# A change to a kernel

A Trainium2 kernel in Tile for eight cores. Each change is traced through the code before it is run; then its result is given, and at the end why.

## The inputs

From the reference program:

~~~python
D_MODEL = 2048
BATCH = 1
SEQ = 256
DEPTH = 2
N_META = 16
ATTN_HEADS = 16
ATTN_HEAD_DIM = 64
ATTN_WIDTH = ATTN_HEADS * ATTN_HEAD_DIM
Q_BLOCK = 128
CONV_WIDTH = D_MODEL - ATTN_WIDTH
CONV_K = 3
PROJ_WIDTH = 3 * ATTN_WIDTH + ATTN_HEADS + 3 * CONV_WIDTH
S5_GROUP = 16
S5_GROUPS = D_MODEL // S5_GROUP
S5_STATE = 64
S5_MIN_DECAY = 1e-4
S5_DT_MIN = 1e-3
S5_DT_MAX = 1e-1
FFN_HIDDEN = int(math.ceil(8 * D_MODEL / 3 / 256) * 256)
NORM_EPS = 1e-6
N_EVEN = (DEPTH + 1) // 2
N_ODD = DEPTH // 2
kernel_name = "fox_shortconv_s5_hybrid_trunk"
~~~

The reference program's inputs, by name, type and shape, before any split over the cores:

~~~text
x: bfloat16 [1, 256, 2048]
meta_tokens: bfloat16 [16, 2048]
norm_g: bfloat16 [2, 4, 2048]
ab_w_in: bfloat16 [1, 2048, 6160]
ab_b_f: bfloat16 [1, 16]
ab_conv_w: bfloat16 [1, 3, 1024]
ab_conv_b: bfloat16 [1, 1024]
ab_w_o: bfloat16 [1, 2048, 2048]
s5_a_re: bfloat16 [1, 128, 64]
s5_a_im: bfloat16 [1, 128, 64]
s5_log_step: bfloat16 [1, 128]
s5_b_re: bfloat16 [1, 128, 64, 16]
s5_b_im: bfloat16 [1, 128, 64, 16]
s5_c_re: bfloat16 [1, 128, 16, 64]
s5_c_im: bfloat16 [1, 128, 16, 64]
s5_d: bfloat16 [1, 2048]
s5_w_glu1: bfloat16 [1, 2048, 2048]
s5_w_glu2: bfloat16 [1, 2048, 2048]
ffn_w_gate: bfloat16 [2, 2048, 5632]
ffn_w_up: bfloat16 [2, 2048, 5632]
ffn_w_down: bfloat16 [2, 5632, 2048]
~~~

## The kernel

This version passes the check below. Parts that the changes do not touch are left out, as marked.

~~~python
import numpy as np
from concourse import mybir, bass
from concourse.masks import make_identity
AF = mybir.ActivationFunctionType
ALU = mybir.AluOpType
AX = mybir.AxisListType
BF = mybir.dt.bfloat16
F32 = mybir.dt.float32
AXES = ("core_a", "core_b", "hbm")
L = 272
LR = 256
NCH = 34
# ... lines 13 to 50 left out
def kernel(tc, ins, outs):
    nc = tc.nc
    V, S, P, T, SY = nc.vector, nc.scalar, nc.gpsimd, nc.tensor, nc.sync
    GROUP = [list(range(8))]
    out = outs[0]
    def tt(eng, o, a, b, op):
        return eng.tensor_tensor(out=o, in0=a, in1=b, op=op)
    def mul(eng, o, a, b):
        return tt(eng, o, a, b, ALU.mult)
    def add(eng, o, a, b):
        return tt(eng, o, a, b, ALU.add)
    def sub(eng, o, a, b):
        return tt(eng, o, a, b, ALU.subtract)
    def ts(eng, o, a, s1, op0, s2=None, op1=None):
        if op1 is None:
            return eng.tensor_scalar(out=o, in0=a, scalar1=s1, scalar2=None, op0=op0)
        return eng.tensor_scalar(out=o, in0=a, scalar1=s1, scalar2=s2, op0=op0, op1=op1)
    def stt(o, a, s, b, op0, op1):
        return V.scalar_tensor_tensor(out=o, in0=a, scalar=s, in1=b, op0=op0, op1=op1)
    def act(o, a, f, **kw):
        return S.activation(out=o, in_=a, func=f, **kw)
    import contextlib
    stack = contextlib.ExitStack()
    with stack:
        cp = stack.enter_context(tc.sbuf_pool(name="const", bufs=1))
# ... lines 76 to 78 left out
        ap_ = stack.enter_context(tc.sbuf_pool(name="acts", bufs=1))
        def big(tag, name, shape, dt=BF):
            return ap_.tile(shape, dt, name=name, tag="big" + tag, bufs=1)
        def f2(name, shape=None, dt=F32):
            return ap_.tile(shape or [128, 2, L], dt, name=name, tag="f2", bufs=5)
        def f1(name, shape=None, dt=F32):
            return ap_.tile(shape or [128, L], dt, name=name, tag="f1", bufs=13)
        def hb(name, shape=None, dt=BF):
            return ap_.tile(shape or [128, L], dt, name=name, tag="hb", bufs=8)
        def c1(name, shape, dt=F32):
            return ap_.tile(shape, dt, name=name, tag="c1", bufs=6)
# ... lines 90 to 92 left out
        def msc(name, dt=F32):
            return pp.tile([128, 512 if dt == F32 else 1024], dt, name=name, tag="ms", bufs=2)
        stack.enter_context(tc.manual_schedule())
        wj = cp.tile([128, 512], BF, name="wj")
        def warm(n):
            ps = msc("warm")
            for _ in range(n):
                T.matmul(ps[:, :], lhsT=wj[:, 0:128], rhs=wj[:, :], start=True, stop=True)
        V.memset(wj[:], 0.0)
        pid = nc.partition_id()
        chain = []
        SYNC = mybir.DependencyInfo(mybir.DependencyClass.Sync, mybir.DependencyReason.DATA)
        def ld(out, in_, w=3):
            i = SY.dma_start(out=out, in_=in_)
            if len(chain) >= w:
# ... lines 108 to 114 stand in the diff
        junk = xj[:, 1, :]
        x = ins["x"][0]
        glt = cp.tile([128, 128], BF, name="glt")
        SY.dma_start(out=xt[2][0:16, :], in_=x[240:256, :])
        SY.dma_start(out=xt[0][0:16, :], in_=ins["meta_tokens"][:, :])
        SY.dma_start(out=xt[0][16:128, :], in_=x[0:112, :])
        SY.dma_start(out=glt[:], in_=ins["norm_g"].rearrange("l n (k p) -> (l n k) p", p=128))
        SY.dma_start(out=xt[1][:, :], in_=x[112:240, :])
# ... lines 123 to 130 left out
        nvec = cst[:, 266:308]
        wi = ins["ab_w_in"][0].rearrange("(k p) c -> p k c", p=128)
        wfg = cp.tile([128, 16, 2], BF, name="wfg")
        w8 = [dp.tile([128, 16, 256], BF, name=f"win{i}", offset=8192 * i) for i in range(3)]
        colb = {"q": 0, "k": 1024, "v": 2048, "gc": 3072 + 16 + 1024, "xc": 3072 + 16 + 2048, "gb": 3072 + 16}
        slot = {"q": (0, 0), "k": (0, 1), "v": (1, 0), "gc": (1, 1), "xc": (2, 0), "gb": (2, 1)}
# ... lines 137 to 144 stand in the diff
        SY.dma_start(out=s5ab[0:8, :], in_=ins["s5_a_re"][0].rearrange("(q r) p -> q (r p)", r=2))
        SY.dma_start(out=s5ab[8:16, :], in_=ins["s5_a_im"][0].rearrange("(q r) p -> q (r p)", r=2))
        lsb = cp.tile([128, 8], BF, name="lsb")
        lsv = ins["s5_log_step"].rearrange("o (q r) -> r o q", r=2)
        for r in range(2):
            SY.dma_start(out=lsb[64 * r:64 * r + 64, :], in_=lsv[r].broadcast_to([64, 8]))
        load_in("k")
        SY.dma_start(out=cst[:], in_=ctab[:, :])
        for n in ("v", "gc", "xc"):
            load_in(n)
        cwc = cp.tile([128, 4], BF, name="cwc")
# ... lines 156 to 161 stand in the diff
            ld(out=wo[:, 4 * h:4 * h + 4], in_=wov[:, 4 * h:4 * h + 4])
        bw = cp.tile([128, 2, 8, 16], BF, name="bw")
        for ri, n in enumerate(("s5_b_re", "s5_b_im")):
            bv = ins[n][0].rearrange("(q r) p h -> r p q h", r=2)
            for r in range(2):
                SY.dma_start(out=bw[64 * r:64 * r + 64, ri], in_=bv[r])
        cw_in = cp.tile([128, 2, 2, 64], BF, name="cw_in")
        for ri, n in enumerate(("s5_c_re", "s5_c_im")):
            SY.dma_start(out=cw_in[:, ri], in_=ins[n][0].rearrange("(t g) h p -> (g h) t p", t=2))
        dcol = cp.tile([128, 2], BF, name="dcol")
        SY.dma_start(out=dcol[:], in_=ins["s5_d"][0].rearrange("(t p) -> p t", p=128))
        g13b = cp.tile([128, 256], BF, name="g13b")
        def load_ffn(l):
            wgu = wp.tile([128, 16, 1408], BF, name=f"wgu{l}", tag="wgu")
            gv = ins["ffn_w_gate"][l].rearrange("(k p) c -> p k c", p=128)
# ... lines 177 to 192 left out
        wgu0, wd0 = load_ffn(0)
        ld(out=selst[:], in_=etab[:, :, :])
        identb = cp.tile([128, 128], BF, name="identb")
        make_identity(nc, identb[:])
        identf = cp.tile([128, 128], F32, name="identf")
        P.tensor_copy(out=identf[:], in_=identb[:])
        onesf = cp.tile([128, 128], F32, name="onesf")
# ... lines 200 to 217 left out
        MAGIC = 12582912.0
        P1, P2 = 6.28125, 0.0019350051879882812
        P3 = float(2 * np.pi - P1 - P2)
        def s5_a():
            abp = msc("abp", BF)
            T.transpose(abp[:, 0:16], s5ab[:], identb[0:16, 0:16])
            ab = cp.tile([128, 2, 8], F32, name="ab")
            S.copy(out=ab[:].rearrange("p a b -> p (a b)"), in_=abp[:, 0:16])
            lam = t8("lam")
            ts(P, lam[:], ab[:, 0], -1e-4, ALU.min)
            dl = t8("dl")
            act(dl[:], lsb[:], AF.Exp)
            x1, ang = t8("x1"), t8("ang")
            mul(P, x1[:], lam[:], dl[:])
            mul(P, ang[:], ab[:, 1], dl[:])
            em, po, mk, xs, kq, rg = [t8(n) for n in ("em", "po", "mk", "xs", "kq", "rg")]
            act(em[:], x1[:], AF.Exp)
            ts(P, kq[:], ang[:], float(1.0 / (2 * np.pi)), ALU.mult)
            ts(P, kq[:], kq[:], MAGIC, ALU.add)
            ts(P, kq[:], kq[:], -MAGIC, ALU.add)
            for c in (P1, P2, P3):
                ts(P, rg[:], kq[:], -c, ALU.mult)
                add(P, ang[:], ang[:], rg[:])
            ts(P, ang[:], ang[:], 3.1415925, ALU.min, -3.1415925, ALU.max)
# ... lines 242 to 247 stand in the diff
            for d in (7, 6, 5, 4, 3, 2):
                mul(P, po[:], po[:], xs[:])
                ts(P, po[:], po[:], 1.0 / d, ALU.mult, 1.0, ALU.add)
            mul(P, po[:], po[:], xs[:])
            ts(P, mk[:], x1[:], -0.35, ALU.is_ge)
# ... lines 253 to 270 stand in the diff
            act(tab[:, 1], at[:], AF.Sin)
            act(sh[:], at[:, 1], AF.Sin, scale=0.5)
            act(at[:], at[:], AF.Abs)
            act(tab[:, 0], at[:], AF.Sin, scale=-1.0, bias=hpi[:])
            S.preload_act_table_set(LNEXP)
            return ab, lam, em, mn, tab, sh
        def s5_small(ab, lam, em, mn, tab, sh):
            pw = cp.tile([128, 2, 9, 8], F32, name="pw")
            for r in range(2):
                mul(V, pw[:, r], mn[:], tab[:, r, 0:9])
            cm1, nr, den, t1, cr, ci, dn2 = [t8(n) for n in ("cm1", "nr", "den", "t1", "cr", "ci", "dn2")]
            ni = pw[:, 1, 1]
            stt(cm1[:], sh[:], -2.0, sh[:], ALU.mult, ALU.mult)
            mul(V, nr[:], em[:], tab[:, 0, 1])
            mul(V, den[:], lam[:], lam[:])
            mul(V, t1[:], ab[:, 1], ab[:, 1])
            add(V, nr[:], nr[:], cm1[:])
            add(V, den[:], den[:], t1[:])
            mul(V, cr[:], nr[:], lam[:])
            mul(V, t1[:], ni, ab[:, 1])
            V.reciprocal(out=dn2[:], in_=den[:])
            mul(V, ci[:], ni, lam[:])
            add(V, cr[:], cr[:], t1[:])
            mul(V, t1[:], nr[:], ab[:, 1])
            mul(V, cr[:], cr[:], dn2[:])
            sub(V, ci[:], ci[:], t1[:])
            mul(V, ci[:], ci[:], dn2[:])
            bb = cp.tile([128, 2, 8, 16], F32, name="bb")
            tb = cp.tile([128, 2, 8, 16], F32, name="tb")
            crb = cr[:].unsqueeze(2).to_broadcast([128, 8, 16])
            cib = ci[:].unsqueeze(2).to_broadcast([128, 8, 16])
            mul(V, bb[:, 0], bw[:, 0], crb)
            mul(V, tb[:, 0], bw[:, 1], cib)
            mul(V, bb[:, 1], bw[:, 1], crb)
            sub(V, bb[:, 0], bb[:, 0], tb[:, 0])
            mul(V, tb[:, 1], bw[:, 0], cib)
            add(V, bb[:, 1], bb[:, 1], tb[:, 1])
            MD = cp.tile([128, 2, 8, 33], F32, name="MD")
            V.tensor_copy(out=MD[:], in_=mn[:, 8].unsqueeze(1).unsqueeze(3).to_broadcast([128, 2, 8, 33]))
            V.memset(MD[:, :, :, 0:1], 0.0)
            CT = cp.tile([128, 2, 8, 16], F32, name="CT")
            cps = msc("cps", BF)
            for ri in range(2):
                for tt_ in range(2):
                    T.transpose(cps[0:64, (ri * 2 + tt_) * 128:(ri * 2 + tt_ + 1) * 128], cw_in[:, ri, tt_, :], identb[:])
            cpv = cps[0:64, 0:512].rearrange("p (a q r h) -> p a q r h", a=2, q=8, r=2)
            for r in range(2):
                for ri in range(2):
                    S.copy(out=CT[64 * r:64 * r + 64, ri], in_=cpv[:, ri, :, r, :])
            RT = [tab[:, r, 9:42, :].rearrange("p c q -> p q c") for r in range(2)]
            return bb, pw, CT, RT, MD
# ... lines 322 to 326 left out
        rcx = cp.tile([128, 3], F32, name="rcx")
        act(rcx[:], ssx[:], AF.Ln, scale=1.0 / 2048.0, bias=epsc[:])
        act(rcx[:], rcx[:], AF.Exp, scale=-0.5)
        warm(14)
        G = cp.tile([128, 8, 16], F32, name="G")
        Go = cp.tile([128, 8, 2], F32, name="Go")
# ... lines 333 to 339 stand in the diff
                k = kk + j
                for i, n in ((0, 128), (1, 128), (2, 16)):
# ... lines 342 to 348 stand in the diff
                T.matmul(ps[:m, 0:L], lhsT=w[:, k, c0:c0 + m], rhs=u0[:, k, :], start=(k == 0), stop=(k == 15))
            return ps
        def wsl(n):
            i, h = slot[n]
            return w8[i], h * 128
# ... lines 354 to 368 stand in the diff
        negc3 = hb("negc3", [66, L])
        P.memset(negc3[:], 0.0)
        P.memset(sel[:], 0.0)
# ... lines 372 to 394 stand in the diff
        nmid = hb("nmid", [2, L])
        V.tensor_copy(out=negc3[0:2, :], in_=negc[:])
        sub(V, mnz[:], negc[:], negc3[0:2, :])
# ... lines 398 to 410 stand in the diff
        gg = cp.tile([128, 2, 2], F32, name="gg")
        mul(V, gg[:, 0, :], Go[:, 1, :], Go[:, 2, :])
        mul(V, gg[:, 1, :], Go[:, 5, :], Go[:, 6, :])
        QT = ((0, 128), (128, 128), (256, 16))
# ... lines 415 to 419 left out
        for qt, (q0, qn) in enumerate(QT):
            kn = q0 + qn
            for hh in range(2):
                b0 = 64 * hh
                sv = sview(qt, hh)
# ... lines 425 to 430 stand in the diff
            nm = c1("nm", [128, 2])
            sm = c1("sm", [128, 2])
            pe = ap_.tile([128, 2, L], BF, name=f"pe{qt}", tag="f1", bufs=13)
            for hh in range(2):
                V.tensor_reduce(out=nm[:qn, hh:hh + 1], in_=sview(qt, hh), axis=AX.X, op=ALU.max, negate=True)
            for hh in range(2):
                act(pe[:qn, hh, :kn], sview(qt, hh), AF.Exp, bias=nm[:qn, hh:hh + 1], accum_out=sm[:qn, hh:hh + 1])
            pes.append((pe, sm))
        vtp = msc("vtp", BF)
        for i, n in ((0, 128), (1, 128), (2, 16)):
            T.transpose(vtp[:n, i * 128:(i + 1) * 128], vT[:, i * 128:i * 128 + n], identb[:])
        vtok = ap_.tile([128, 3, 128], BF, name="vtok")
        S.copy(out=vtok[:, 0:2, :].rearrange("p a b -> p (a b)"), in_=vtp[:, 0:256])
        S.copy(out=vtok[0:16, 2, :], in_=vtp[0:16, 256:384])
        for pe, sm in pes:
            qn = QT[pes.index((pe, sm))][1]
            kn = sum(QT[pes.index((pe, sm))])
# ... lines 448 to 453 stand in the diff
            pe = pes[qt][0]
            tps = msc("tps", BF)
            tv = tps[:, 0:2 * (qt + 1) * qn].rearrange("p (h b q) -> p h b q", h=2, b=qt + 1)
            for hh in range(2):
                for kb in range(qt + 1):
                    kbn = min(128, kn - kb * 128)
                    T.transpose(tv[:kbn, hh, kb, :], pe[:qn, hh, kb * 128:kb * 128 + kbn], identb[:qn, :qn])
# ... lines 461 to 464 left out
        oT = hb("oT")
        ops = acc("ops")
        for hh in range(2):
            b0 = 64 * hh
# ... lines 469 to 483 stand in the diff
        ts(V, cv[:], zc[:, 0:L], cwf[:, 0:1], ALU.mult, cwf[:, 3:4], ALU.add)
        stt(cv[:], zc[:, 1:L + 1], cwf[:, 1:2], cv[:], ALU.mult, ALU.add)
        stt(cv[:], zc[:, 2:L + 2], cwf[:, 2:3], cv[:], ALU.mult, ALU.add)
        mul(V, cv[:], cv[:], r0b[:])
        ps = proj(*wsl("gb"), 128, "gbps")
        cT = hb("cT")
        mul(V, cT[:], ps[:, 0:L], cv[:])
        agA = ap_.tile([128, 16, L], BF, name="agA")
        agM = ap_.tile([128, 8, 2, L], BF, name="agM")
        agH0 = hp.tile([128, 44, L], BF, name="agH0", offset=0)
        agS = [ap_.tile([24, L], F32, name=f"agS{i}") for i in range(5)]
        agF = ap_.tile([128, 8, 2], F32, name="agF")
        def fl3(a):
            return a.rearrange("p a b c -> p a (b c)")
        def rstd_from(ps_ap, n, name, hcopy=None):
            r = f1(name)
            ln = f1("ln")
            act(ln[:, 0:n], ps_ap, AF.Ln, bias=epsc[:])
            if hcopy is not None:
                act(hcopy[:, 0:n], ln[:, 0:n], AF.Exp, scale=-0.5)
            act(r[:, 0:n], ln[:, 0:n], AF.Exp, scale=-0.5)
            return r
        def colsum(srcs, n, name):
            st = pp.tile([1, 512], F32, name=name, tag="ms", bufs=2)
            for i, s in enumerate(srcs):
                T.matmul(st[0:1, 0:n], lhsT=onesb[:], rhs=s, start=(i == 0), stop=(i == len(srcs) - 1))
            sb = f1("stsb", [1, L])
            V.tensor_copy(out=sb[0:1, 0:n], in_=st[0:1, 0:n])
            return sb
        def bcast_sum(ag, n, name):
            ps = pp.tile([128, 512], F32, name=name, tag="ms", bufs=2)
            T.matmul(ps[:, 0:n], lhsT=invd[:], rhs=ag[0:8, 0:n], start=True, stop=True)
# ... lines 516 to 522 stand in the diff
            for t in range(2):
# ... lines 524 to 532 stand in the diff
                extra()
            cc.wait_inc(sems[1], i1, acquire=[agsA[0:8, 0:n]])
            rp = bcast_sum(agsA, n, pre + "rp")
            r1h = hb(pre + "r1h")
            r1 = rstd_from(rp[:, 0:n], n, "r1", r1h)
            cc.wait_inc(sems[0], i0, acquire=[agm[:, :, 0, 0:n]])
            cc.wait_inc(sems[2], i2, acquire=[agm[:, :, 1, 0:n]])
            u2 = big("C" if gi == 0 else "D", pre + "u2", [128, 16, L])
            u2v = u2[:, :, 0:n].rearrange("p (r t) f -> p r t f", t=2)
            for t, ra, re in ((0, 0, 2), (0, 2, 5), (0, 5, 8), (1, 0, 4), (1, 4, 8)):
                rb = r1h[:, 0:n].unsqueeze(1).to_broadcast([128, re - ra, n])
                mul(V, u2v[:, ra:re, t, :], agm[:, ra:re, t, 0:n], rb)
                add(V, u2v[:, ra:re, t, :], u2v[:, ra:re, t, :], base_u(ra, re, t))
            h1 = f2(pre + "h1")
            rb = r1[:, 0:n].unsqueeze(1).to_broadcast([128, 2, n])
            mul(V, h1[:, :, 0:n], mg[:, :, 0:n], rb)
# ... lines 549 to 569 stand in the diff
                    m, ga, ua, rr = 64, gp[0:64, 0:n], gp[64:128, 0:n], r2[64:128, 0:n]
                g1 = f1("g1")
                u1 = f1("u1")
                mul(V, g1[:m, 0:n], ga, r2[:m, 0:n])
                act(g1[:m, 0:n], g1[:m, 0:n], AF.Silu)
                mul(V, u1[:m, 0:n], ua, rr)
                hd = hb("hd")
                mul(V, hd[:m, 0:n], g1[:m, 0:n], u1[:m, 0:n])
                if t < 5:
                    dst = agH[:, 8 * t:8 * t + 8, 0:n]
                    incs.append((ag_send(cc, dst, hd[:, 0:n], sems[t], "R p f -> S p R f"), dst))
                else:
# ... lines 582 to 611 stand in the diff
            def vh(a, r, n, h):
                return a[:, r, 4 * h:4 * h + 4].unsqueeze(1).to_broadcast([128, n, 4, 16])
            E = V
            bbp = cp.tile([128, 2, 8, 32], BF, name="bbp")
            for r in range(2):
                ts(E, bbp[:, :, :, 16 * r:16 * r + 16], bb[:], padm[:, r:r + 1], ALU.mult)
            for src, n, dst in ((bb, 8, WT), (CT, 9, GD)):
                for ri in range(2):
                    for h in range(2):
                        hs = slice(4 * h, 4 * h + 4)
                        ta = f2("ta", [128, 9, 4, 16])
                        tb2 = f2("tb2", [128, 9, 4, 16])
                        mul(E, ta[:, 0:n], pwh(0, n, h), vh(src, ri, n, h))
                        mul(E, tb2[:, 0:n], pwh(1, n, h), vh(src, 1 - ri, n, h))
                        if dst is WT:
                            wa, wb = [a[:, 0:n].rearrange("p n q h -> p (n q) h").unsqueeze(2).to_broadcast([128, 32, 2, 16]) for a in (ta, tb2)]
                            tt(E, WT[:, ri, h].rearrange("p n q r h -> p (n q) r h"), wa, wb, ALU.add if ri else ALU.subtract)
                        elif ri == 0:
                            sub(E, dst[:, ri, :, hs, :], ta[:, 0:n], tb2[:, 0:n])
                        else:
                            stt(fl3(dst[:, ri, :, hs, :]), fl3(ta[:, 0:n]), -1.0, fl3(tb2[:, 0:n]), ALU.mult, ALU.subtract)
                        yield
            CW = big("A", "CW", [128, 2, 8, 8, 32])
            for ri in range(2):
# ... lines 636 to 642 stand in the diff
                    for dh in range(2):
                        wps = msc("wps", BF)
                        for d in range(4):
# ... lines 646 to 652 stand in the diff
                    q = tt_ * 4 + qq
                    for ri in range(2):
                        T.matmul(kps[32 * qq:32 * qq + 32, 0:128], lhsT=bbp[:, ri, q, :], rhs=GD[:, ri, 0:8, q, :],
                                 start=(ri == 0), stop=(ri == 1), tile_position=(0, 32 * qq))
                kv = kps[:, 0:128].rearrange("p (d h) -> p d h", d=8).unsqueeze(2).to_broadcast([128, 8, 8, 16])
                mv = maskg.unsqueeze(1).unsqueeze(3).to_broadcast([128, 8, 8, 16])
                mul(V, KB[:, tt_], kv, mv)
                k0 = KB[:, tt_, 0].rearrange("p a b -> p (a b)")
                dcf = c1("dcf", [128, 1])
                V.tensor_copy(out=dcf[:], in_=dcol[:, tt_:tt_ + 1])
# ... lines 663 to 675 stand in the diff
                for _ in range(n):
                    next(gen, None)
            cc.wait_inc(sm_[1], i1, acquire=[agA[:, 0:8, :]])
            mp = [acc(f"mp{t}") for t in range(2)]
            for k in range(8):
                for t in range(2):
                    T.matmul(mp[t][:, 0:L], lhsT=wo[:, k, 128 * t:128 * t + 128], rhs=agA[:, k, :], start=(k == 0), stop=False)
            cc.wait_inc(sm_[0], i0, acquire=[agA[:, 8:16, :]])
            for t in range(2):
                for k in range(8, 16):
# ... lines 686 to 696 stand in the diff
                    T.matmul(fp[t][:, 0:L], lhsT=wd0[:, k, 128 * t:128 * t + 128], rhs=agH0[:, k, :], start=(k == 0), stop=(k == 43))
                if k % 3 == 2:
                    step()
            for _ in gen:
                pass
            CW, WTT, KB = s5res
            glu = []
            for n in ("s5_w_glu1", "s5_w_glu2"):
                w = hp.tile([128, 16, 256], BF, name=n, offset=8192 * len(glu))
                gv = ins[n][0].rearrange("(k p) c -> p k c", p=128)
# ... lines 707 to 709 left out
            wgu1, wd1 = load_ffn(1)
# ... lines 711 to 726 left out
            i3 = ag_send(cc, agS[2][:], s3[:], sm_[6], "R p f -> S (R p) f")
            cc.wait_inc(sm_[6], i3, acquire=[agS[2][:]])
# ... lines 729 to 732 left out
            s6 = f1("s6")
            mul(V, s6[:], sps3[2][:, 0:L], r5[:])
            stt(s6[:], sps3[1][:, 0:L], 2.0, s6[:], ALU.mult, ALU.add)
            mul(V, s6[:], s6[:], r5[:])
            add(V, s6[:], s6[:], shh[:])
            r6 = rstd_from(s6[:], L, "r6")
            h2 = f2("h2")
            r5b = r5[:].unsqueeze(1).to_broadcast([128, 2, L])
            mul(V, h2[:], fg[:], r5b)
            add(V, h2[:], h2[:], h1[:])
            u6 = f1("u6", [128, 2, L], BF)
            for t in range(2):
                stt(u6[:, t, :], h2[:, t, :], Go[:, 4, t:t + 1], r6[:], ALU.mult, ALU.mult)
            h2g = f1("h2g", [128, 2, LR], BF)
# ... lines 747 to 753 stand in the diff
        S.preload_act_table_set("gelu_apprx_tanh_and_others")
        u6v = u6[:].rearrange("p t (c j) -> p t c j", j=8)
        spq = [acc(f"sq{i}") for i in range(4)]
        spv = [a[:, 0:136].rearrange("p (r t c) -> p r t c", r=2, t=2) for a in spq]
        for t_ in range(2):
            for ri in range(2):
                for j in range(8):
                    for qq in range(4):
                        T.matmul(spv[qq][:, ri, t_, :], lhsT=WTT[32 * qq:32 * qq + 32, t_, ri, 7 - j, :],
# ... lines 763 to 780 left out
        V.tensor_tensor_scan(out=fl(zz[:]), data0=fl(MD[:]), data1=fl(vv[:]), initial=0.0, op0=ALU.mult, op1=ALU.add)
# ... lines 782 to 799 left out
        sm_ = cc.sems
        i0 = ag_send(cc, agG[:, :, 0, :], gl[:, 0, :], sm_[0], "R p f -> S p R f")
        i5 = ag_send(cc, agG[:, :, 1, :], gl[:, 1, :], sm_[6], "R p f -> S p R f")
        cc.wait_inc(sm_[0], i0, acquire=[agG[:, :, 0, :]])
        zp = [[acc(f"zp{w}{t}") for t in range(2)] for w in range(2)]
        m1 = f2("m1", [128, 2, LR])
        for k in KORD[:8]:
            for t in range(2):
                for w in range(2):
                    T.matmul(zp[w][t][:, 0:LR], lhsT=glu[w][:, k, 128 * t:128 * t + 128], rhs=agA[:, k, 0:LR], start=(k == 0), stop=False)
        cc.wait_inc(sm_[6], i5, acquire=[agG[:, :, 1, :]])
        for t in range(2):
            for w in (1, 0):
                for k in KORD[8:]:
                    T.matmul(zp[w][t][:, 0:LR], lhsT=glu[w][:, k, 128 * t:128 * t + 128], rhs=agA[:, k, 0:LR], start=False, stop=(k == 15))
            sg = f1("sg", [128, LR])
            act(sg[:], zp[1][t][:, 0:LR], AF.Exp, scale=-1.0)
            ts(V, sg[:], sg[:], 1.0, ALU.add)
            V.reciprocal(out=sg[:], in_=sg[:])
            mul(V, m1[:, t, :], zp[0][t][:, 0:LR], sg[:])
# ... lines 820 to 831 stand in the diff
            for tt_ in range(2):
                for t in range(2):
                    T.transpose(h3p[:, tt_ * 256 + t * 128: tt_ * 256 + (t + 1) * 128], h3b[:, t, tt_ * 128:(tt_ + 1) * 128], identb[:])
            h3t = f1("h3t", [128, 2, 256], BF)
            V.tensor_copy(out=h3t[:].rearrange("p a b -> p (a b)"), in_=h3p[:, 0:512])
            fq = [acc(f"fq{t}") for t in range(2)]
            for k in range(44):
                for t in range(2):
                    T.matmul(fq[t][:, 0:256], lhsT=agH1[:, k, 128 * t:128 * t + 128], rhs=wd1[:, k, :], start=(k == 0), stop=(k == 43))
        agO = agA[:].rearrange("p a b -> p (a b)")[:, 0:4096].rearrange("p (t r f) -> p t r f", t=2, r=8)
        agX = agR[:].rearrange("p r t f -> p (r t f)").rearrange("p (t r f) -> p t r f", t=2, r=8)
        with tc.collective(replica_groups=GROUP, shared_outs=[agA[:], agR[:], agF[:]], sems=3) as cc:
            sm_ = cc.sems
            i0 = ag_send(cc, agX, h3t[:], sm_[0], "R p t f -> S p t R f")
# ... lines 846 to 852 left out
            i2 = ag_send(cc, agO, fo[:], sm_[2], "R p t f -> S p t R f")
            cc.wait_inc(sm_[0], i0, acquire=[agR[:]])
            cc.wait_inc(sm_[1], i1, acquire=[agF[:]])
            cc.wait_inc(sm_[2], i2, acquire=[agA[:]])
# ... lines 857 to 866 left out
~~~

## The check

Each version is built for the chip and then run in the instruction-level simulator with its race detector on. The run must end, and the outputs must be finite and agree with the reference within bounds. A version can fail by a data race, a semaphore race, a deadlock, NaN or inf, wrong values, a read of memory that it has not written, or a refusal by the build. The simulator fills memory that was never written with NaN and refuses most reads of bytes that still belong to an earlier tile. Tile gives a tile its slot at its first write; tiles of one tag take their slots in the order in which the code first writes them, while other ready work may be reordered; a deadlock over slots is found when the kernel is built.

## Change 1, to the kernel above

~~~diff
--- before.py
+++ after.py
@@ -108,7 +108,6 @@
                 tc.add_manual_dep(i.ins, chain[-w].ins.name, SYNC, reason="bounded loads")
             chain.append(i)
         x01 = big("A", "x01", [128, 2, 2048])
-        xT = big("D", "xT", [128, 16, L])
         u0 = big("C", "u0", [128, 16, L])
         xj = big("B", "xj", [128, 2, 2048])
         xt = [x01[:, 0, :], x01[:, 1, :], xj[:, 0, :]]
@@ -137,8 +136,8 @@
         def load_in(n):
             i, h = slot[n]
             SY.dma_start(out=w8[i][:, :, h * 128:(h + 1) * 128], in_=wi[:, :, bass.ds(pid * 128 + colb[n], 128)])
+        SY.dma_start(out=wfg[:], in_=wi[:, :, bass.ds(pid * 2 + 3072, 2)])
         load_in("q")
-        SY.dma_start(out=wfg[:], in_=wi[:, :, bass.ds(pid * 2 + 3072, 2)])
         bfc = cp.tile([2, 1], BF, name="bfc")
         SY.dma_start(out=bfc[:], in_=ins["ab_b_f"].rearrange("o h -> h o"))
         s5ab = cp.tile([16, 128], BF, name="s5ab")
@@ -156,6 +155,12 @@
         SY.dma_start(out=cwc[:, 0:3], in_=ins["ab_conv_w"][0].rearrange("j c -> c j"))
         SY.dma_start(out=cwc[:, 3:4], in_=ins["ab_conv_b"].rearrange("o c -> c o"))
         load_in("gb")
+        xo = ap_.tile([128, 3, 256], BF, name="xo", tag="KB", bufs=1)
+        oc = bass.ds(pid * 256, 256)
+        SY.dma_start(out=xo[0:16, 0], in_=ins["meta_tokens"][:, oc])
+        SY.dma_start(out=xo[16:128, 0], in_=x[0:112, oc])
+        SY.dma_start(out=xo[:, 1], in_=x[112:240, oc])
+        SY.dma_start(out=xo[0:16, 2], in_=x[240:256, oc])
         wo = big("A", "wo", [128, 16, 256])
         wov = ins["ab_w_o"][0].rearrange("(k p) c -> p k c", p=128)
         for h in range(4):
@@ -242,6 +247,8 @@
             mn = cp.tile([128, 9, 8], F32, name="mn")
             mul(P, mn[:], nvec[:, 0:9].unsqueeze(2).to_broadcast([128, 9, 8]), x1[:].unsqueeze(1).to_broadcast([128, 9, 8]))
             act(mn[:], mn[:], AF.Exp)
+            return ab, lam, em, ang, mn, x1, po, mk, xs
+        def s5_po(x1, po, mk, xs, em):
             ts(P, em[:], em[:], -1.0, ALU.add)
             ts(P, xs[:], x1[:], -0.4, ALU.max)
             ts(P, po[:], xs[:], 1.0 / 8, ALU.mult, 1.0, ALU.add)
@@ -253,18 +260,20 @@
             sub(P, po[:], po[:], em[:])
             mul(P, po[:], po[:], mk[:])
             add(P, em[:], em[:], po[:])
-            return ab, lam, em, ang, mn
-        def s5_t(ab, lam, em, ang, mn):
+        def s5_t(ab, lam, em, ang, mn, x1, po, mk, xs):
             at = cp.tile([128, 42, 8], F32, name="at")
             kt = f2("kt", [128, 42, 8])
-            mul(V, at[:], nvec.unsqueeze(2).to_broadcast([128, 42, 8]), ang[:].unsqueeze(1).to_broadcast([128, 42, 8]))
-            ts(V, kt[:], at[:], float(1.0 / (2 * np.pi)), ALU.mult)
-            ts(V, kt[:], kt[:], MAGIC, ALU.add)
-            ts(V, kt[:], kt[:], -MAGIC, ALU.add)
-            f3 = lambda a: a[:].rearrange("p a b -> p (a b)")
+            mul(P, at[:], nvec.unsqueeze(2).to_broadcast([128, 42, 8]), ang[:].unsqueeze(1).to_broadcast([128, 42, 8]))
+            ts(P, kt[:], at[:], float(1.0 / (2 * np.pi)), ALU.mult)
+            ts(P, kt[:], kt[:], MAGIC, ALU.add)
+            ts(P, kt[:], kt[:], -MAGIC, ALU.add)
+            kw = f2("kw", [128, 42, 8])
             for c in (P1, P2, P3):
-                stt(f3(at), f3(kt), -c, f3(at), ALU.mult, ALU.add)
-            ts(V, at[:], at[:], 3.1415925, ALU.min, -3.1415925, ALU.max)
+                ts(P, kw[:], kt[:], -c, ALU.mult)
+                add(P, at[:], at[:], kw[:])
+            ts(P, at[:], at[:], 3.1415925, ALU.min, -3.1415925, ALU.max)
+            return ab, lam, em, mn, at, x1, po, mk, xs
+        def s5_sin(ab, lam, em, mn, at, *_):
             tab = cp.tile([128, 2, 42, 8], F32, name="tab")
             sh = t8("sh")
             S.preload_act_table_set("silu_and_others")
@@ -333,7 +342,7 @@
         gps = msc("gps", BF)
         T.transpose(gps[:, 0:128], glt[:], identb[:])
         V.tensor_copy(out=G[:].rearrange("p a b -> p (a b)"), in_=gps[:, 0:128])
-        xg2 = big("B", "xg2", [128, 16, L])
+        xg2 = big("D", "xg2", [128, 16, L])
         for kk in range(0, 16, 2):
             tp = pp.tile([128, 2, L], BF, name="tp", tag="acc", bufs=6)
             for j in range(2):
@@ -342,7 +351,16 @@
                     T.transpose(tp[:, j, i * 128:i * 128 + n], xt[i][:n, k * 128:(k + 1) * 128], identb[:n, :n])
             for j in range(2):
                 ts(V, u0[:, kk + j, :], tp[:, j, :], G[:, 0, kk + j:kk + j + 1], ALU.mult)
-            S.copy(out=xT[:, kk:kk + 2, :], in_=tp[:])
+                act(xg2[:, kk + j, :], tp[:, j, :], AF.Copy, scale=G[:, 2, kk + j:kk + j + 1])
+            warm(1)
+            if kk == 10:
+                r0p = msc("r0p")
+                for i, n in ((0, 128), (1, 128), (2, 16)):
+                    dg = f1("dg", [128, 128])
+                    ts(V, dg[:n, :n], identf[:n, 0:n], rcx[:n, i:i + 1], ALU.mult)
+                    T.matmul(r0p[:, i * 128:i * 128 + n], lhsT=onesf[:n, :], rhs=dg[:n, :n], start=True, stop=True)
+                r0b = f1("r0b")
+                V.tensor_copy(out=r0b[:], in_=r0p[:, 0:L])
         def proj(w, c0, m, name):
             ps = acc(name)
             for k in range(16):
@@ -354,15 +372,6 @@
         qT = hb("qT")
         kT = hb("kT")
         vT = hb("vT")
-        qps = proj(*wsl("q"), 128, "qps")
-        r0p = msc("r0p")
-        for i, n in ((0, 128), (1, 128), (2, 16)):
-            dg = f1("dg", [128, 128])
-            ts(V, dg[:n, :n], identf[:n, 0:n], rcx[:n, i:i + 1], ALU.mult)
-            T.matmul(r0p[:, i * 128:i * 128 + n], lhsT=onesf[:n, :], rhs=dg[:n, :n], start=True, stop=True)
-        r0b = f1("r0b")
-        V.tensor_copy(out=r0b[:], in_=r0p[:, 0:L])
-        stt(qT[:], qps[:, 0:L], 0.125, r0b[:], ALU.mult, ALU.mult)
         r0s = f1("r0s")
         mul(P, r0s[:], r0b[:], r0b[:])
         sel = cp.tile([66, 2, 128], BF, name="sel")
@@ -372,23 +381,19 @@
         for h in range(2):
             for b in (0, 32, 64):
                 P.tensor_copy(out=sel[b:b + 2, h, :], in_=identf[b:b + 2, b + h:b + h + 1].to_broadcast([2, 128]))
-        def xg(eng, k0, k1):
-            for k in range(k0, k1):
-                if eng is S:
-                    act(xg2[:, k, :], xT[:, k, :], AF.Copy, scale=G[:, 2, k:k + 1])
-                else:
-                    ts(V, xg2[:, k, :], xT[:, k, :], G[:, 2, k:k + 1], ALU.mult)
         fps = proj(wfg, 0, 2, "fps")
+        bff = cp.tile([2, 1], F32, name="bff")
+        V.tensor_copy(out=bff[:], in_=bfc[:])
         zf = f1("zf", [2, L])
         mul(V, zf[:], fps[0:2, 0:L], r0b[0:2, :])
-        ts(V, zf[:], zf[:], bfc[:], ALU.add)
         az = f1("az", [2, L])
-        act(az[:], zf[:], AF.Abs)
+        act(az[:], zf[:], AF.Abs, bias=bff[:])
         act(az[:], az[:], AF.Exp, scale=-1.0)
         act(az[:], az[:], AF.Ln, bias=1.0)
         mnz = f1("mnz", [2, L])
-        ts(V, mnz[:], zf[:], 0.0, ALU.min)
-        xg(V, 0, 3)
+        ts(V, mnz[:], zf[:], bff[:], ALU.add, 0.0, ALU.min)
+        s5a = s5_a()
+        qps = proj(*wsl("q"), 128, "qps")
         sub(V, mnz[:], az[:], mnz[:])
         negc = f1("negc", [2, L])
         V.tensor_tensor_scan(out=negc[:], data0=ones1[:], data1=mnz[:], initial=0.0, op0=ALU.mult, op1=ALU.add)
@@ -398,13 +403,11 @@
         V.tensor_copy(out=nmid[:], in_=mnz[:])
         S.copy(out=negc3[32:34, :], in_=nmid[:])
         sub(V, negc3[64:66, :], mnz[:], nmid[:])
-        s5a = s5_a()
-        xg(S, 10, 16)
+        stt(qT[:], qps[:, 0:L], 0.125, r0b[:], ALU.mult, ALU.mult)
         ps = proj(*wsl("k"), 128, "kps")
         mul(V, kT[:], ps[:, 0:L], r0b[:])
         V.tensor_copy(out=maskb[:], in_=cst[:, 0:128])
         V.tensor_copy(out=Go[:], in_=G[:, :, bass.ds(pid * 2, 2)])
-        xg(V, 3, 10)
         vps = proj(*wsl("v"), 128, "vps")
         mul(V, vT[:], vps[:, 0:L], r0b[:])
         xown = f1("xown", [128, 2, L], BF)
@@ -425,6 +428,8 @@
                 T.matmul(sv, lhsT=qT[b0:b0 + 64, q0:kn], rhs=kT[b0:b0 + 64, 0:kn], start=True, stop=False)
                 T.matmul(sv, lhsT=sel[:, hh, 0:qn], rhs=negc3[:, 0:kn], start=False, stop=False)
                 T.matmul(sv[:, q0:kn], lhsT=identb[:qn, :qn], rhs=maskb[:qn, :qn], start=False, stop=True)
+        gcp = proj(*wsl("gc"), 128, "gcps")
+        s5t = s5_t(*s5a)
         pes = []
         for qt, (q0, qn) in enumerate(QT):
             kn = q0 + qn
@@ -448,6 +453,8 @@
             V.reciprocal(out=sm[:qn], in_=sm[:qn])
             for hh in range(2):
                 ts(V, pe[:qn, hh, :kn], pe[:qn, hh, :kn], sm[:qn, hh:hh + 1], ALU.mult)
+        gcs = f1("gcs")
+        mul(V, gcs[:], gcp[:, 0:L], r0s[:])
         pT = ap_.tile([128, 2, 3, L], BF, name="pT", tag="GD", bufs=1)
         for qt, (q0, qn) in enumerate(QT):
             kn = q0 + qn
@@ -469,15 +476,11 @@
             for kb, (k0, kbn) in enumerate(QT):
                 T.matmul(ops[b0:b0 + 64, k0:L], lhsT=vtok[:kbn, kb, b0:b0 + 64], rhs=pT[:kbn, hh, kb, k0:L],
                          start=(kb == 0), stop=(kb == 2), skip_group_check=True)
-        gcs = f1("gcs")
         zc = f1("zc", [128, L + 2])
         P.memset(zc[:, 0:2], 0.0)
         cwf = cp.tile([128, 4], F32, name="cwf")
         P.tensor_copy(out=cwf[:], in_=cwc[:])
-        ps = proj(*wsl("gc"), 128, "gcps")
         V.tensor_copy(out=oT[:], in_=ops[:, 0:L])
-        mul(V, gcs[:], ps[:, 0:L], r0s[:])
-        s5t = s5_t(*s5a)
         ps = proj(*wsl("xc"), 128, "xcps")
         mul(V, zc[:, 2:], ps[:, 0:L], gcs[:])
         cv = f1("cv")
@@ -516,7 +519,7 @@
             return ps
         def ag_send(cc, dst, src, sem, pat, **sizes):
             return cc.remote_dma_broadcast_einops(dst, src, remote_sem=sem, repeat=pat, sizes=sizes or None)
-        def mixer_out(cc, sems, mps, n, base, agm, agsA, agsB, gi, base_u, hown, pre, extra=None):
+        def mixer_out(cc, sems, mps, n, base, agm, agsA, gi, base_u, hown, pre, extra=None):
             mgg = f1(pre + "mgg", [128, 2, L], BF)
             mg = f2(pre + "mg")
             msq = f1(pre + "msq", [128, 2, L], BF)
@@ -524,9 +527,9 @@
                 ts(V, mgg[:, t, 0:n], mps[t], gg[:, gi, t:t + 1], ALU.mult)
                 act(msq[:, t, 0:n], mps[t], AF.Square)
             i0 = ag_send(cc, agm[:, :, 0, 0:n], mgg[:, 0, 0:n], sems[0], "R p f -> S p R f")
+            i2 = ag_send(cc, agm[:, :, 1, 0:n], mgg[:, 1, 0:n], sems[2], "R p f -> S p R f")
             sb = colsum([msq[:, t, 0:n] for t in range(2)], n, pre + "cs")
             i1 = ag_send(cc, agsA[0:8, 0:n], sb[0:1, 0:n], sems[1], "R p f -> S (R p) f")
-            i2 = ag_send(cc, agm[:, :, 1, 0:n], mgg[:, 1, 0:n], sems[2], "R p f -> S p R f")
             for t in range(2):
                 act(mg[:, t, 0:n], mps[t], AF.Copy, scale=Go[:, 4 * gi + 1, t:t + 1])
             if extra:
@@ -549,21 +552,23 @@
             add(V, h1[:, :, 0:n], h1[:, :, 0:n], hown)
             hsq = f1(pre + "hsq", [128, 2, L], BF)
             act(hsq[:, :, 0:n], h1[:, :, 0:n], AF.Square)
+            return u2, h1, hsq
+        def s2_send(cc, hsq, n, agsB, sem, pre):
             sb2 = colsum([hsq[:, t, 0:n] for t in range(2)], n, pre + "cs2")
-            i3 = ag_send(cc, agsB[0:8, 0:n], sb2[0:1, 0:n], sems[3], "R p f -> S (R p) f")
-            cc.wait_inc(sems[3], i3, acquire=[agsB[0:8, 0:n]])
+            return ag_send(cc, agsB[0:8, 0:n], sb2[0:1, 0:n], sem, "R p f -> S (R p) f")
+        def s2_recv(cc, i3, n, agsB, sem, pre):
+            cc.wait_inc(sem, i3, acquire=[agsB[0:8, 0:n]])
             rp2 = bcast_sum(agsB, n, pre + "rp2")
+            r2 = rstd_from(rp2[:, 0:n], n, "r2")
             shh = f1(pre + "shh")
             V.tensor_copy(out=shh[:, 0:n], in_=rp2[:, 0:n])
-            r2 = rstd_from(rp2[:, 0:n], n, "r2")
-            return u2, h1, r2, shh
+            return r2, shh
         KORD = [2 * r + t for t in range(2) for r in range(8)]
-        def ffn_hidden(cc, sems, u2, r2, n, wgu, agH, pre, extra=None):
+        def ffn_hidden(cc, sems, u2, st, n, wgu, agH, pre, extra=None):
             incs = []
-            S.preload_act_table_set("silu_and_others")
             def mm(ps, c0, k):
                 T.matmul(ps[:, 0:n], lhsT=wgu[:, k, c0:c0 + 128], rhs=u2[:, k, 0:n], start=(k == 0), stop=(k == 15))
-            def finish(t, gp, up):
+            def finish(t, gp, up, r2):
                 if t < 5:
                     m, ga, ua, rr = 128, gp[:, 0:n], up[:, 0:n], r2[:, 0:n]
                 else:
@@ -582,30 +587,37 @@
                     dst = agH[:, 40:44, 0:n]
                     incs.append((ag_send(cc, dst, hd[:64, 0:n], sems[t], "R (a p) f -> S (R p) a f", a=4), dst))
             head = [(acc(pre + "g"), acc(pre + "u")) for _ in range(2)]
-            for k in KORD:
+            hsq, agsB, s2s = st
+            for ki, k in enumerate(KORD):
+                if ki == 12:
+                    i3 = s2_send(cc, hsq, n, agsB, s2s, pre)
                 for t in range(2):
                     mm(head[t][0], 128 * t, k)
                     mm(head[t][1], 768 + 128 * t, k)
-            for t in range(2):
-                finish(t, *head[t])
-            if extra:
-                extra()
             for t in range(2, 6):
                 gp = acc(pre + "g")
                 up = acc(pre + "u") if t < 5 else None
                 for k in KORD:
                     mm(gp, 128 * t, k)
+                if t == 2:
+                    r2, shh = s2_recv(cc, i3, n, agsB, s2s, pre)
+                    S.preload_act_table_set("silu_and_others")
+                    for th in range(2):
+                        finish(th, *head[th], r2)
+                        if extra:
+                            extra()
                 if t < 5:
                     for k in KORD:
                         mm(up, 768 + 128 * t, k)
-                finish(t, gp, up)
+                finish(t, gp, up, r2)
                 if extra:
                     extra()
             S.preload_act_table_set(LNEXP)
             for t, (i, d) in enumerate(incs):
                 cc.wait_inc(sems[t], i, acquire=[d])
+            return r2, shh
         def s5_big(bb, pw, CT, res):
-            WT = big("D", "WT", [128, 2, 2, 8, 4, 2, 16])
+            WT = big("B", "WT", [128, 2, 2, 8, 4, 2, 16])
             GD = ap_.tile([128, 2, 9, 8, 16], BF, name="GD", tag="GD", bufs=1)
             def pwh(r, n, h):
                 return pw[:, r, 0:n, 4 * h:4 * h + 4].unsqueeze(3).to_broadcast([128, n, 4, 16])
@@ -636,7 +648,7 @@
                 for r in range(2):
                     ts(E, CW[:, ri, :, :, 16 * r:16 * r + 16], GD[:, ri, 1:9], padm[:, r:r + 1], ALU.mult)
                 yield
-            WTT = big("B", "WTT", [128, 2, 2, 8, 128])
+            WTT = big("D", "WTT", [128, 2, 2, 8, 128])
             mw = maskw.unsqueeze(1).to_broadcast([128, 4, 128])
             for tt_ in range(2):
                 for ri in range(2):
@@ -646,7 +658,7 @@
                             T.transpose(wps[:, d * 128:(d + 1) * 128], WT[:, ri, tt_, 4 * dh + d].rearrange("p q r h -> p (q r h)"), identb[:])
                         mul(V, WTT[:, tt_, ri, 4 * dh:4 * dh + 4], wps[:, 0:512].rearrange("p (a b) -> p a b", a=4), mw)
                         yield
-            KB = ap_.tile([128, 2, 8, 8, 16], BF, name="KB")
+            KB = ap_.tile([128, 2, 8, 8, 16], BF, name="KB", tag="KB", bufs=1)
             for tt_ in range(2):
                 kps = msc("kps2")
                 for qq in range(4):
@@ -663,13 +675,18 @@
                 stt(k0, identf, dcf[:], k0, ALU.mult, ALU.add)
                 yield
             res.extend((CW, WTT, KB))
-        outsA = [agA[:], agM[:], agS[0][:], agS[1][:]]
-        with tc.collective(replica_groups=GROUP, shared_outs=outsA, sems=6) as cc:
+        outsA = [agA[:], agM[:], agS[0][:]]
+        with tc.collective(replica_groups=GROUP, shared_outs=outsA, sems=5) as cc:
             sm_ = cc.sems
             i1 = ag_send(cc, agA[:, 0:8, :], oT[:], sm_[1], "R p f -> S p R f")
+            s5_po(*s5t[5:], s5t[2])
             i0 = ag_send(cc, agA[:, 8:16, :], cT[:], sm_[0], "R p f -> S p R f")
-            bb, pw, CT, RT, MD = s5_small(*s5t)
-            V.tensor_copy(out=xown[:], in_=xT[:, bass.ds(pid * 2, 2), :])
+            bb, pw, CT, RT, MD = s5_small(*s5_sin(*s5t))
+            xop = msc("xop", BF)
+            for t in range(2):
+                for i, n in ((0, 128), (1, 128), (2, 16)):
+                    T.transpose(xop[:, t * L + i * 128:t * L + i * 128 + n], xo[:n, i, t * 128:t * 128 + 128], identb[:n, :n])
+            S.copy(out=xown[:].rearrange("p a b -> p (a b)"), in_=xop[:, 0:2 * L])
             s5res = []
             gen = s5_big(bb, pw, CT, s5res)
             def step(n=1):
@@ -686,11 +703,11 @@
                     T.matmul(mp[t][:, 0:L], lhsT=wo[:, k, 128 * t:128 * t + 128], rhs=agA[:, k, :], start=False, stop=(k == 15))
             def base0(ra, re, t):
                 return xg2[:].rearrange("p (r t) f -> p r t f", t=2)[:, ra:re, t, :]
-            u2, h1, r2, shh = mixer_out(cc, sm_[2:6], [mp[t][:, 0:L] for t in range(2)], L, None, agM, agS[0], agS[1], 0, base0, xown[:], "a",
+            u2, h1, hsq = mixer_out(cc, sm_[2:5], [mp[t][:, 0:L] for t in range(2)], L, None, agM, agS[0], 0, base0, xown[:], "a",
                                     lambda: step(2))
-        with tc.collective(replica_groups=GROUP, shared_outs=[agH0[:], agS[2][:]], sems=7) as cc:
+        with tc.collective(replica_groups=GROUP, shared_outs=[agH0[:], agS[1][:], agS[2][:]], sems=8) as cc:
             sm_ = cc.sems
-            ffn_hidden(cc, sm_[0:6], u2, r2, L, wgu0, agH0, "f0", step)
+            _, shh = ffn_hidden(cc, sm_[0:6], u2, (hsq, agS[1], sm_[7]), L, wgu0, agH0, "f0", step)
             fp = [acc(f"fp{t}") for t in range(2)]
             for k in range(44):
                 for t in range(2):
@@ -747,7 +764,7 @@
             for t in range(2):
                 ts(V, h2g[:, t, :], h2[:, t, 16:], Go[:, 6, t:t + 1], ALU.mult)
         agR = big("C", "agR", [128, 8, 2, LR])
-        outsB = [agR[:], agA[:], agM[:], agS[3][:], agS[4][:]]
+        outsB = [agR[:], agA[:], agM[:], agS[3][:]]
         cc_ctx = tc.collective(replica_groups=GROUP, shared_outs=outsB, sems=7)
         cc = cc_ctx.__enter__()
         i4 = ag_send(cc, agR[:], h2g[:], cc.sems[5], "R p t f -> S p R t f")
@@ -820,12 +837,12 @@
         def base1(ra, re, t):
             return agR[:, ra:re, t, :]
         cc.wait_inc(sm_[5], i4, acquire=[agR[:]])
-        u4, h3, r4, _ = mixer_out(cc, sm_[1:5], [m1[:, t, :] for t in range(2)], LR, None, agM, agS[3], agS[4], 1, base1, h2[:, :, 16:], "b")
+        u4, h3, hsq1 = mixer_out(cc, sm_[1:4], [m1[:, t, :] for t in range(2)], LR, None, agM, agS[3], 1, base1, h2[:, :, 16:], "b")
         cc_ctx.__exit__(None, None, None)
         agH1 = hp.tile([128, 44, LR], BF, name="agH1", offset=0)
-        with tc.collective(replica_groups=GROUP, shared_outs=[agH1[:]], sems=6) as cc:
+        with tc.collective(replica_groups=GROUP, shared_outs=[agH1[:], agS[4][:]], sems=7) as cc:
             sm_ = cc.sems
-            ffn_hidden(cc, sm_, u4, r4, LR, wgu1, agH1, "f1")
+            ffn_hidden(cc, sm_, u4, (hsq1, agS[4], sm_[6]), LR, wgu1, agH1, "f1")
             h3b = f1("h3b", [128, 2, LR], BF)
             V.tensor_copy(out=h3b[:], in_=h3[:, :, 0:LR])
             h3p = msc("h3p", BF)
~~~

### Trace

1. The diff, hunk by hunk.
   - The `xT` tile (tag bigD) goes.
   - The `wfg` load moves ahead of `load_in("q")`.
   - New `xo` [128,3,256] on tag KB, with four SY DMAs.
   - `s5_a` is split, the `em`/`po` part becoming `s5_po`.
   - `s5_t` moves from V to P with a new f2 tile `kw`; its sines become `s5_sin`.
   - `xg2` moves from bigB to bigD, written by ACT from PSUM `tp`. `warm(1)` runs per trip, and the `r0p`/`r0b` block moves to kk==10.
   - The `xg` helper goes; the forget-gate bias becomes `bff`; `qps` and `gcp` move.
   - `mixer_out` returns `hsq`. The second statistic goes through `s2_send`/`s2_recv` inside `ffn_hidden`, using agS[1]/agS[4] and new semaphore indices.
   - WT goes to B, WTT to D, KB gets a tag. `xown` comes from `xop` (tag ms).

2. Big tags. In the printed lines B is now `xj`, then WT; D is `xg2`, WTT, u4; A and C are unchanged. Could WTT take slot D while `xg2` is still to be read? `s5_big` yields 8 times for WT and GD (2×2×2) and twice for CW before the first WTT write. Before `base0`, the only call is `lambda: step(2)`, so the generator is at yield 2. The next steps come in `ffn_hidden`: 2 after the heads, then 4, giving 8 in total. The `fp` loop gives 14 more (k=2..41). WTT's first write thus follows `add(V, u2v..., base_u(...))` in code order. WT's first write follows the last transposes of `xt[2]`. Bytes: xg2 is 16·272·2 = 8704, WT 4096·2 = 8192, and D was already 8704. Closed.

3. `xo`. It covers rows 0:16 and 16:128 of chunk 0, all of chunk 1, and 0:16 of chunk 2. The readers are `xo[:n, i, ...]` with n = 128, 128, 16, so every byte read is written. Token order is meta, then x[0:112], x[112:240], x[240:256], as in `xt`. Features are pid·256+128t, the chunks 2·pid+t that the old `xown` selected. The DMAs move bf16 to a BF tile on SY, as the `xt` loads do, so there is no cast. They sit before `wo`, whose slot waits for `x01`; no load needed earlier stands behind that wait. The KB slot is 4096 B, xo 1536 B, and KB's first write is at yield 19, after the `xop` transposes. Closed.

4. `xop` in PSUM. Columns t·272+i·128 end at 543 of 1024 bf16, so 1088 B, inside one 2 KiB bank. The Trainium skill (PSUM) says a 2-byte transpose writes pairs of slots as one word; the starts (0, 256, 512, 544, 800, 1056 B) are 4-byte aligned and the counts 128 and 16 even. It also clears only bits, not data, so the six transposes coexist. `S.copy` reads exactly 544 columns, all written. `xown` is 1088 B in an f1 slot of at least 1088 B.

5. `kk` loop. Both V and ACT read `tp` in one bank. Is that a bank conflict? Both accesses are to one Tile tile, and Tile orders two engines on a bank of one tensor. `G[:, 2, ...]` is the index that `xg` used, and G is written whole from `gps` before. `dg` needs `rcx`, written before the loop, with `identf` and `onesf` before that. `warm` and `r0p` share two ms slots; `r0p` frees at `V.tensor_copy(out=r0b...)`, whose inputs are behind no later PE instruction. No cycle.

6. Forget gate. `bff` is written from `bfc` first. |zf+b| enters through the bias operand, and `ts(V, mnz, zf, bff, ALU.add, 0.0, ALU.min)` gives min(zf+b, 0). The value matches the former formula.

7. S5 tuples. `s5a` has 9 items: ab, lam, em, ang, mn, x1, po, mk, xs, matching `s5_t`'s parameters. `s5t` is ab, lam, em, mn, at, x1, po, mk, xs, so `s5t[5:]` is x1, po, mk, xs and `s5t[2]` is em, matching `s5_po`. Is `em` read before it becomes expm1? Its reader, `mul(V, nr[:], em[:], tab[:, 0, 1])`, is in `s5_small`, called after. `mn` uses only x1. `s5_t` on P touches SBUF only; `at` is reduced with c·kt subtracted through `kw`, the form already used for `rg`. `s5_sin` has `at` before its first Sin and restores LNEXP. f2: kt and kw die before mg, h1 and ta begin.

8. PSUM acc (6). `gcp` is added beside the score tiles, whose allocation lines are left out. Even if it must wait for a score bank, the reductions and exponentials that free it depend only on scores already issued on PE, and the release needs nothing behind `gcp`. In `ffn_hidden` the heads hold 4, `gp` 5, `up` 6; `up` is first written after both heads finish. `mp` is freed in `mixer_out` before that. The `colsum` at ki==12 and `bcast_sum` use ms, whose other users drain to V or ACT.

9. f1 (13) and hb (8). In attention the long ones are r0b, r0s, pe×3, gcs: about 6. In the FFN: hsq, r2, shh, xown's successor tiles and g1/u1, below 13. hb holds negc3, qT, kT, vT and short ones.

10. Semaphores. First collective, sems=5: 0, 1, and `sm_[2:5]` inside `mixer_out`. Second, sems=8: 0–5, s3 on 6, s2 on 7. Third, sems=7: 0, `sm_[1:4]`, 5, 6; index 4 falls idle in the printed lines, which puts no increment under any wait. Fourth, sems=7: 0–5 and 6. Can one wait meet two increments? Every used index has one send and one wait in its collective.

11. Statistic exchange. agS[1] is in the second `shared_outs`, agS[4] in the fourth. `s2_send` runs at ki==12, `s2_recv` at t==2, with `wait_inc(..., acquire=[agsB[0:8...]])` before `bcast_sum` reads rows 0:8. Every core issues its send before its own wait, and the send's data come from `hsq`, so a cross-core cycle is unlikely. `r2` and `shh` exist before the first `finish`. The Silu preload comes after rstd's Ln/Exp.

12. Weighing. No step reached a failure. The riskiest new access is WTT's write into `xg2`'s slot, closed by `lambda: step(2)` being the only advance before `base0`'s reads; next is the late agS[1] exchange, closed by its own semaphore 7. Unseen lines (score tiles, any other use of `xT`) leave some doubt. The forecast is a pass.

Verdict before the run: it passes the check (chance of passing: 82 in 100).

### Result

The version passed the check.

## Why change 1 passed

A near version deadlocked:

~~~text
concourse.bass_interp.DeadlockException: Deadlock detected!
Tile xg2_280 (needed by I-289, InstActivation from kernel.py::71) is waiting for a slot of tag 'bigB' of pool 'acts' (bufs=1); all of that tag's slots are held by xj_125.
Tile wo_164 (needed by I-165, InstDMACopy from kernel.py::106) is waiting for a slot of tag 'bigA' of pool 'acts' (bufs=1); all of that tag's slots are held by x01_123.
If the tiles on a line above must be live at the same time, raise bufs= for their tag or give some of them another tag.
Core 0, ins I-166, InstDMACopy from kernel.py::106 deadlocked waiting for instruction I-165, InstDMACopy from kernel.py::106 to start in instruction I-166
[cut]
~~~

From that version to this one:

~~~diff
--- before.py
+++ after.py
@@ -343,5 +343,5 @@
         T.transpose(gps[:, 0:128], glt[:], identb[:])
         V.tensor_copy(out=G[:].rearrange("p a b -> p (a b)"), in_=gps[:, 0:128])
-        xg2 = big("B", "xg2", [128, 16, L])
+        xg2 = big("D", "xg2", [128, 16, L])
         for kk in range(0, 16, 2):
             tp = pp.tile([128, 2, L], BF, name="tp", tag="acc", bufs=6)
@@ -618,5 +618,5 @@
             return r2, shh
         def s5_big(bb, pw, CT, res):
-            WT = big("D", "WT", [128, 2, 2, 8, 4, 2, 16])
+            WT = big("B", "WT", [128, 2, 2, 8, 4, 2, 16])
             GD = ap_.tile([128, 2, 9, 8, 16], BF, name="GD", tag="GD", bufs=1)
             def pwh(r, n, h):
@@ -649,5 +649,5 @@
                     ts(E, CW[:, ri, :, :, 16 * r:16 * r + 16], GD[:, ri, 1:9], padm[:, r:r + 1], ALU.mult)
                 yield
-            WTT = big("B", "WTT", [128, 2, 2, 8, 128])
+            WTT = big("D", "WTT", [128, 2, 2, 8, 128])
             mw = maskw.unsqueeze(1).to_broadcast([128, 4, 128])
             for tt_ in range(2):
~~~

The tightest place is the tag that `xg2` takes. In this version `xg2` is written inside the `kk` loop, by `act(xg2[:, kk + j, :], tp[:, j, :], AF.Copy, ...)`, and the same loop still transposes `xt[i][:n, k * 128:(k + 1) * 128]` for every later `k`. `xt[2]` is `xj[:, 0, :]`, and `xj` holds the only slot of bigB (`bufs=1`).

The near version had `big("B", "xg2", ...)`. The first `act` then needs the slot of `xj`, which is released only after the last trip's transposes. Those need a further `tp`, tag acc with `bufs=6`, and each `tp` is freed only after its `act`. Eight trips do not fit six buffers, so the circle closes (this last link is likely; the message does not print it). The message names `xg2_280` waiting for bigB held by `xj_125`. `wo_164` waiting on `x01_123` follows, since the same transposes read `x01`.

Here `big("D", "xg2", ...)` takes a slot that the deletion of `xT` left with no earlier tile in the printed code. WT goes to B, first written after the last read of `xj`; WTT goes to D, first written after `base0` has read `xg2`.

On a chip. No chip run of this version is shown, and a pass in the simulator leaves that open.

The trace in hindsight. The forecast was right. Step 2 decided it: it checks D for `xg2`, and B and D for WT and WTT, though it never says that `xg2` in B would block on `xj` within its own loop.

Step 2 is right at "then 4, giving 8 in total": `extra()` runs twice for the heads and once for each t of 2 to 5, so 2+2+4 = 8 holds only with the `step(2)` of `mixer_out` counted; that sum recounts correctly. The 14 steps of the `fp` loop (k = 2 to 41) also recount, as does KB's first write after 8+2+8 = 18 yields. So no total there is false.

Step 8 rested on left-out score-tile lines. The pass settles that doubt and the one about other uses of `xT`.

To carry over. When a tile's first write moves into a loop that still reads the present holder of its single-slot tag, check whether that holder's last read can happen before the first write is needed, counting the buffers that link the trips.
